# A change to a kernel

A Trainium2 kernel in raw Bass. Each change is traced through the code before it is run; then its result is given, and at the end why.

## The inputs

From the reference program:

~~~python
D_MODEL = 1024
BATCH = 1
SEQ = 512
DEPTH = 1
MIX_DIM = D_MODEL
RWKV_HEADS = 8
RWKV_HEAD_DIM = 64
RWKV_DIM = RWKV_HEADS * RWKV_HEAD_DIM
LORA_W = 64
LORA_A = 64
LORA_G = 128
DIFF_HEADS = 4
DIFF_HEAD_DIM = 64
DIFF_DIM = DIFF_HEADS * 2 * DIFF_HEAD_DIM
RWKV_COLS = 3 * RWKV_DIM + LORA_W + LORA_A + LORA_G
DIFF_COLS = 3 * DIFF_DIM
IN_COLS = RWKV_COLS + DIFF_COLS
Q_BLOCK = 128
D_FF = 2816
CONV_WIDTH = 3
DECAY_SCALE = math.exp(-0.5)
RWKV_LN_EPS = 64e-5
NORM_EPS = 1e-6
SUBLN_EPS = 1e-5
NEG_INF = -1e30
D_CONV = D_MODEL // 2
D_POOL = D_MODEL // 2
D_SC = D_MODEL // 2
CONV_A_K = 31
SC_K = 3
POOL_WINDOWS = (2, 4, 8, 16)
N_POOL_GROUPS = len(POOL_WINDOWS)
POOL_GROUP_DIM = D_POOL // N_POOL_GROUPS
POOL_OUT_DIM = D_MODEL // N_POOL_GROUPS
MAX_WINDOW = max(POOL_WINDOWS)
N_BRANCH = 3
PROJ_SPLITS = (D_CONV, 2 * D_CONV, 2 * D_CONV + D_POOL, 2 * D_CONV + D_POOL + D_SC,
               2 * D_CONV + D_POOL + 2 * D_SC, 2 * D_CONV + D_POOL + 3 * D_SC)
def setup_inputs(seed=0):
    out = dict(first_inputs(seed))
    for name, value in second_inputs(seed + 1).items():
        if name != "x":
            out[name + "_2"] = value
    return out
def setup_inputs(seed=0):
    import zlib
    import numpy as np
    out = dict(_drawn_inputs(seed))
    spreads = {}
    factors = {'k_k': 6.963,
     'ln_x_b': 4.177,
     'lambda_q1': 5.401,
     'conv_b': 2.723,
     'norm_mix_g_2': 3.634,
     'conv_a_b_2': 21.926,
     'ln_a_g_2': 34.076,
     'ln_a_b_2': 30.727,
     'pool_scale_2': 7.391,
     'norm_x_g_2': 8.0,
     'norm_mem_g_2': 8.0,
     'norm_ffn_g_2': 4.288,
     'b_rg_2': 29.867,
     'b_re_2': 49.485,
     'norm_f_g_2': 7.901}
    for name, (base, spread) in spreads.items():
        noise = np.random.default_rng([zlib.crc32(name.encode()), seed]).standard_normal(out[name].shape)
        drawn = base * np.exp(spread * noise) if base else spread * noise
        out[name] = __import__('jax').numpy.asarray(drawn.astype(out[name].dtype))
    for name, factor in factors.items():
        out[name] = (out[name] * factor).astype(out[name].dtype)
    return out
~~~

## The kernel

This version passes the check below. Parts that the changes do not touch are left out, as marked.

~~~python
import math
from contextlib import ExitStack
import concourse.bass as bass
from concourse import mybir
F32 = mybir.dt.float32
F32R = mybir.dt.float32r
ALU = mybir.AluOpType
ACT = mybir.ActivationFunctionType
AX = mybir.AxisListType
P = 128
D = 1024
S = 512
# ... lines 13 to 67 left out
def build(nc, xT, memT, wstream, params, consts, lora, poolw, normf, out):
    with ExitStack() as ctx:
# ... lines 70 to 173 left out
        most = at("most", [2], ar + 57 * KB + 384)
# ... lines 175 to 223 left out
        names = ("lam_dot lora_act at_sc at_mx at_e at_p at_t at_te at_o at_sq at_ss at_sd at_done rk_up rk_upg "
# ... lines 225 to 230 left out
                 "f_toke f_mask f_count f_flag f_g f_idx f_tx f_xh f_xl f_silu f_hid f_ht f_hh f_hl f_y f_ye "
# ... lines 232 to 342 left out
        def _(pe):
# ... lines 344 to 662 left out
                    block_tiles(n + 1 + x, t + 4 + 2 * x, (n + 1 + x) % RING, (t + 4 + 2 * x) % 4)
                    pooled(4 * q + x)
            for b in range(4):
                n, t = B0["gate"] + 10 + b, T0["gate"] + 24 + 2 * b
                block_tiles(n, t, n % RING, t % 4)
                if b == 0:
                    pe.wait_ge(s["la_in"], 1)
                    mm(mb[:, 0, :], ones, sqa[:, :], start=True, stop=True).then_inc(s["la_mu"], 1)
                elif b == 1:
                    pe.wait_ge(s["la_sum"], 4)
                    for x in range(TT):
                        last = mm(mb[:, 1, x:x + 1], sqa[:, x * P:(x + 1) * P], ones[:, 0:1], start=True,
                                  stop=True)
                    last.then_inc(s["la_var"], 1)
                elif b == 2:
                    pe.wait_ge(s["la_rr"], 1)
                    for y in range(TT):
                        last = mm(mb[:, 1, y * P:(y + 1) * P], hn[:, y:y + 1].to_broadcast([P, P]), ident,
                                  start=True, stop=True)
                    last.then_inc(s["la_sp"], 1)
            for b in range(2):
                half_tiles(B0["gate"] + 14 + b, T0["gate"] + 32 + 4 * b, (AH, AL), None if b else s["ac_ready"])
            stage_blocks("o", 1, (s["mg_ready"], KT + 1))
            norm_sums(5, 2)
            stage_blocks("o", 1, None, start=1)
            norm_spread(5, 2)
            stage_blocks("o", 2, None, start=2)
            stage_blocks("kv", 4, (s["mem_ready"], 1), (MH, ML), ns=N_MEM)
            for b in range(4, 8):
                token_tiles(B0["kv"] + b, T0["kv"] + 2 * b, (MH, ML), ((0,), (1,)))
            norm(6)
            stage_blocks("q", 4, (xn_ready, 25))
            def x_scores(u):
                h, i = divmod(u, TT)
                pe.wait_ge(evac, T0["q"] + 8)
                if u >= 3:
                    pe.wait_ge(s["xs_e"], u - 2)
                for k in range(2):
                    last = mm(x_bank(u), QX[:, 2 * h + k, i * P:(i + 1) * P], KX[:, 2 * h + k, :],
                              start=(k == 0), stop=(k == 1))
                last.then_inc(s["xs_sc"], 1)
            def x_turn(u):
                pe.wait_ge(s["xs_p"], u + 1)
                if u >= 2:
                    pe.wait_ge(s["xs_te"], u - 1)
                for j in range(2):
                    last = nc.tensor.transpose(mb[:, 2 + u % 2, j * P:(j + 1) * P], PX[:, u % 2, j * P:(j + 1) * P],
                                               ident)
                last.then_inc(s["xs_t"], 1)
            def x_out(h):
                pe.wait_ge(s["xs_te"], TT * (h + 1))
                if h:
                    pe.wait_ge(s["xs_done"], 2 * h)
                for v in range(2):
                    for j in range(2):
                        last = mm(acc[:, v, :], VX[:, j, h * 256 + v * P:h * 256 + (v + 1) * P], PTx[:, j, :],
                                  start=(j == 0), stop=(j == 1))
                    last.then_inc(s["xs_o"], 1)
            x_scores(0)
            x_scores(1)
            for u in range(4 * TT):
                if u + 2 < 4 * TT:
                    x_scores(u + 2)
                x_turn(u)
                if u % TT == TT - 1:
                    x_out(u // TT)
            def router(k):
                pe.wait_ge(s["rx_lo"], k + 1)
                return mm3(mb[:, 2, :], (wrh[:, k, :], wrl[:, k, :]), (XRH[:, k, :], XRL[:, k, :]), k == 0, k == KT - 1)
            for b in range(4):
                stage_blocks("xo", 1, (s["xs_done"], 1) if b == 0 else None, start=b)
                if b:
                    router(2 * b - 2)
                    router(2 * b - 1)
            router(6)
            router(7).then_inc(s["rt_lg"], 1)
            norm_sums(7)
            pe.wait_ge(s["rt_exp"], 1)
            pe.wait_ge(evac, T0["xo"] + 8)
            for t in range(TT):
                last = nc.tensor.transpose(acc[:, t, 0:P], LGT[:, t * P:(t + 1) * P], ident)
            last.then_inc(s["rt_lg"], 1)
            def spread_gate(i, e):
                pe.wait_ge(s["f_g"], i + 1)
                if not isinstance(i, int) or 4 * i + e >= 2:
                    if isinstance(i, int) or e >= 2:
                        pe.wait_ge(s["hid_ready"], i * 8 + (22 + 2 * (e - 1)))
                for t in range(TT):
                    last = mm(mb[:, 2 + e % 2, t * P:(t + 1) * P], gcur[:, t, e:e + 1].to_broadcast([P, P]), ident,
                              start=True, stop=True)
                last.then_inc(s["f_ht"], 1)
            def slot_rows(g):
                for e in range(4):
                    if e == 0 or g == 0:
                        pe.wait_ge(s["f_g"], 4 * g + (e + 1 if g == 0 else 4))
                    if g == 0 and e >= 2:
                        pe.wait_ge(s["f_idx"], e - 1)
                    for t in range(TT):
                        last = mm(mb[:, e % 2 if g == 0 else 1, 8 * g + 2 * e:8 * g + 2 * e + 2], G1[:, t, e, :],
                                  tokr[:, t, :], start=(t == 0), stop=(t == TT - 1))
                    if g == 0:
                        last.then_inc(s["f_count"], 1)
                if g:
                    last.then_inc(s["f_count"], 4)
            def turn_slots(i, e):
                pe.wait_ge(s[f"in_row{e}"], i * 16 + 16)
                pair = 0 if isinstance(i, int) and (i, e) == (0, 1) else 2
                if not isinstance(i, int) or (i, e) > (0, 1):
                    pe.wait_ge(s["f_xl"], i * 8 + 2 * e)
                for k in range(KT):
                    last = nc.tensor.transpose(acc[:, pair + k // 4, (k % 4) * P:(k % 4 + 1) * P],
                                               XSL[:, e, k * P:(k + 1) * P], ident)
                last.then_inc(s["f_tx"], 1)
            def turn_rows(q):
                t, half = q // 2, q % 2
                for k in range(4):
                    last = nc.tensor.transpose(acc[:, 2 + q % 2, k * P:(k + 1) * P],
                                               XT[:, 4 * half + k, t * P:(t + 1) * P], ident)
                last.then_inc(s["f_tok"], 1)
            def gathered(i, first=False, last_group=False):
                n0, t0 = B0["moe"], T0["moe"]
                if first:
                    pe.wait_ge(s["f_xl"], 4)
                def turn_hidden(b):
                    pe.wait_ge(s["f_hid"], i * 8 + (b + 1))
                    if b >= 2:
                        pe.wait_ge(s["f_hl"], i * 8 + (b - 1))
                    else:
                        pe.wait_ge(s["f_ye"], i * 8 + 1)
                    nc.tensor.transpose(mb[:, 2 + b % 2, 0:P], tmp[:, b % 2, P:2 * P], ident).then_inc(s["f_ht"], 1)
                for b in range(8):
                    pe.wait_ge(split_done, i * 12 + (n0 + b + 1))
                    if b >= 2:
                        pe.wait_ge(s["f_hid"], i * 8 + (b - 1))
                    e, slot = b // 2, (n0 + b) % RING
                    for k in range(KT):
                        if b % 2 == 0 and k % 4 == 0:
                            pe.wait_ge(s["f_xl"], i * 8 + (2 * e + k // 4 + 1))
                        last = mm3(acc[:, b % 2, 0:2 * P],
                                   (XH[:, k, e * P:(e + 1) * P], XL[:, k, e * P:(e + 1) * P]),
                                   (wh[:, slot, k].rearrange("p a b -> p (a b)"),
                                    wl[:, slot, k].rearrange("p a b -> p (a b)")), k == 0, k == KT - 1)
                    last.then_inc(acc_ready, 2)
                    if b:
                        turn_hidden(b - 1)
                    if first and b < 4:
                        turn_slots(b // 2, (2 + b) % 4)
                    elif b % 2 and not last_group:
                        turn_slots(i + 1, e)
                    if first and b in (5, 7):
                        slot_rows(2 + b // 7)
                    if b % 2 and last_group:
                        for q in (b - 1, b):
                            pe.wait_ge(s["f_toke"], 8 + max(0, q - 1))
                            turn_rows(q)
                turn_hidden(7)
                if first:
                    pe.wait_ge(s["f_idx"], 16)
                for b in range(4):
                    slot = (n0 + 8 + b) % RING
                    pe.wait_ge(split_done, i * 12 + (n0 + 8 + b + 1))
                    for e in range(4):
                        if b >= 2 and e % 2 == 0:
                            pe.wait_ge(s["f_ye"], i * 8 + (2 * (b - 2) + e // 2 + 2))
                        for x in (2 * e, 2 * e + 1):
                            if b == 0:
                                pe.wait_ge(s["f_hl"], i * 8 + (x + 1))
# ... lines 830 to 877 left out
            def link(ins):
                chain_n[0] += 1
                ins.then_inc(achain, 1)
                act.wait_ge(achain, chain_n[0])
# ... lines 882 to 1305 left out
        def _(dve):
            v = nc.vector
            state = {"sem": dchain, "base": 0, "n": 0}
            def link(ins):
                state["n"] += 1
                ins.then_inc(state["sem"], 1)
                dve.wait_ge(state["sem"], state["base"] + state["n"])
# ... lines 1313 to 1592 left out
            def group(name, i, hidden, last=False):
# ... lines 1594 to 1602 left out
                else:
                    gsrc = gateg[:, :, :, :].rearrange("p g t e -> p (g t e)")
                    src = gsrc[:, 16 * i:16 * i + 16] if not loop_i else gsrc[:, bass.ds(i * 16, 16)]
                    v.tensor_copy(gcur[:, :, :].rearrange("p t e -> p (t e)"), src).then_inc(s["f_g"], 1)
# ... lines 1607 to 1905 left out
            def place_first():
                link(v.tensor_copy(pcur[:, :, :], posn[:, 0]))
                for e in range(5):
                    if e < 4:
                        v.tensor_tensor(G1[:, :, e, :], cs("count").unsqueeze(1).to_broadcast([P, TT, P]),
                                        pcur[:, :, e:e + 1].to_broadcast([P, TT, P]),
                                        ALU.is_equal).then_inc(s["f_g"], 1)
                    if e:
                        dve.wait_ge(s["f_count"], e + 1)
                        v.tensor_copy(rows_in[:, e - 1:e], mb[:, (e - 1) % 2, 2 * e - 2:2 * e - 1]).then_inc(s["f_idx"], 1)
            def place(g):
                link(v.tensor_copy(pcur[:, :, :], posn[:, g]))
                v.tensor_tensor(G1[:, :, :, :].rearrange("p t e c -> p (t e) c"),
                                cs("count").unsqueeze(1).to_broadcast([P, 16, P]),
                                pcur[:, :, :].rearrange("p t e -> p (t e)").unsqueeze(2).to_broadcast([P, 16, P]),
                                ALU.is_equal).then_inc(s["f_g"], 4)
            def place_rows(g):
                dve.wait_ge(s["f_count"], 4 * g + 5)
                rows = mb[:, 1, 8 * g:8 * g + 8].rearrange("p (e x) -> p e x", x=2)[:, :, 0]
                v.tensor_copy(rows_in[:, 4 * g:4 * g + 4], rows).then_inc(s["f_idx"], 4)
            def find_slots():
                r = lambda j: rt[:, j, :].rearrange("p (t c) -> p t c", t=TT)
                by_e = rt3[:, :, :, :].rearrange("p t g e -> p g t e")
                base = cs("base").rearrange("p (g e) -> p g e", g=4).unsqueeze(2).to_broadcast([P, 4, TT, 4])
                link(v.tensor_tensor(by_e, posn[:, :, :, :], base, ALU.add))
                link(v.tensor_tensor(by_e, by_e, r(5).rearrange("p t g -> p g t").unsqueeze(3).to_broadcast([P, 4, TT, 4]),
                                     ALU.mult))
                link(v.tensor_reduce(r(7), rt3[:, :, :, :].rearrange("p t g e -> p t e g"), AX.X, ALU.add))
                for x, hot in enumerate((15, 18)):
                    link(v.tensor_tensor(r(8), r(7), r(hot), ALU.mult))
                    link(v.tensor_reduce(slot_of[:, x, :], r(8), AX.X, ALU.add))
                v.tensor_copy(rows_out[:, :, :], slot_of[:, :, :]).then_inc(s["f_mask"], 1)
            def slots_lower(i, e):
                pair = 0 if isinstance(i, int) and (i, e) == (0, 1) else 2
                for h in range(2):
                    dve.wait_ge(s["f_xh"], i * 8 + (2 * e + h + 1))
                    dst = slice(4 * h, 4 * h + 4), slice(e * P, (e + 1) * P)
                    v.tensor_tensor(XL[:, dst[0], dst[1]], acc[:, pair + h, :].rearrange("p (k c) -> p k c", k=4),
                                    XH[:, dst[0], dst[1]].bitcast(F32), ALU.subtract).then_inc(s["f_xl"], 1)
            def gathered(i, first=False, last=False):
                def hidden_lower(b):
                    dve.wait_ge(s["f_hh"], i * 8 + (b + 1))
                    v.tensor_tensor(GHL[:, b, :], mb[:, 2 + b % 2, 0:P], GHH[:, b, :].bitcast(F32),
                                    ALU.subtract).then_inc(s["f_hl"], 1)
                for b in range(8):
                    dve.wait_ge(s["f_silu"], i * 8 + (b + 1))
                    v.tensor_tensor(tmp[:, b % 2, P:2 * P], acc[:, b % 2, P:2 * P], tmp[:, b % 2, 0:P],
                                    ALU.mult).then_inc(s["f_hid"], 1)
                    low_moe(b + 3, i)
                    if b:
                        hidden_lower(b - 1)
                    if first and b < 4:
                        slots_lower(b // 2, (2 + b) % 4)
                    elif b % 2 and not last:
                        slots_lower(i + 1, b // 2)
                    if first and b in (4, 6):
                        place(b // 2)
                    if first and b in (5, 7):
                        place_rows(b // 2)
                low_moe(11, i)
                hidden_lower(7)
                for b in range(3):
                    low_moe(12 + b, i)
            def weighted(h, t):
                dve.wait_ge(s[f"in_row{t}"], 32 * h + 96)
                c = slice(h * S, (h + 1) * S)
                for x in range(2):
                    ins = v.scalar_tensor_tensor(out=XTK[:, t, c], in0=YG[x][:, t, :], scalar=wtwo[:, x, t:t + 1],
                                                 in1=XTK[:, t, c], op0=ALU.mult, op1=ALU.add)
                    if x == 0:
                        link(ins)
                ins.then_inc(s["xf_ready" if h else "f_w"], 1)
            def final(t):
                dve.wait_ge(s["fs_ready"], t + 1)
                link(v.reciprocal(fsd[:, t:t + 1], fsd[:, t:t + 1]))
                v.scalar_tensor_tensor(out=XTK[:, t, :], in0=XTK[:, t, :], scalar=fsd[:, t:t + 1], in1=NF[:, :],
                                       op0=ALU.mult, op1=ALU.mult).then_inc(s["final_ready"], 1)
            norm_recip(7)
            route()
            dve.wait_ge(s["f_count"], 1)
# ... lines 1986 to 1992 stand in the diff
            crowded = dve.value_load(flag[0:1, 0:1])
            place(1)
            place_rows(1)
            find_slots()
            slots_lower(0, 0)
            slots_lower(0, 1)
            dve.wait_ge(in_rest, 64)
            with dve.If(crowded > 0):
                dve.wait_ge(s["stored"], 16 * TT)
                v.nop().then_inc(s["f_idx"], 8)
                for g in range(4):
                    for e in range(4):
                        dve.wait_ge(s[f"in_row{e}"], 16 * g + 16)
                    if g < 3:
                        v.nop().then_inc(s["f_tx"], 4 if g else 2)
                v.nop().then_inc(s["y_out0"], 16 * 4)
                v.nop().then_inc(s["y_out1"], 16 * 4)
                for h in range(2):
                    for t in range(TT):
                        dve.wait_ge(s[f"in_row{t}"], 32 * h + 96)
                    if h == 0:
                        v.nop().then_inc(s["f_w"], TT)
                operand(7, "norm_ffn")
                loop(3, 16 + 8, lambda i: group("moe", i, 8))
                group("moe", 3, 8, last=True)
                for t in range(TT):
                    final(t)
            with dve.Else():
                before = dict(state)
                state.update(sem=s["fchain"], base=0, n=0)
                gathered(0, first=True)
                with dve.Fori(1, 3) as i:
                    gathered(i)
                gathered(3, last=True)
                for t in range(TT):
                    weighted(0, t)
                for t in range(TT):
                    weighted(1, t)
                    if t:
                        final(t - 1)
                final(TT - 1)
                state.update(before)
def pack(inputs):
    import numpy as np
    g = {n: np.asarray(a) for n, a in inputs.items()}
    W = {n: g[n][0] for n in ("w_in", "w_out", "w_up", "w_down", "w_in_2", "w_a_out_2", "w_c_out_2", "w_o_2",
                              "w_xq_2", "w_xkv_2", "w_xo_2", "w_e_gate_2", "w_e_up_2", "w_e_down_2")}
    def tile(w, c):
        t = w[:, c:c + P].reshape(-1, P, P).transpose(1, 0, 2)
        if t.shape[1] < KT:
            t = np.concatenate([t, np.zeros((P, KT - t.shape[1], P), t.dtype)], axis=1)
        return t
    tiles = []
    order = [12 * P, 13 * P] + [c * P for c in (4, 5, 6, 7, 0, 1, 2, 3, 8, 9, 10, 11)] \
        + [c * P for c in range(14, 26)]
    tiles += [tile(W["w_in"], c) for c in order]
    tiles += [tile(W["w_out"], m * P) for m in range(KT)]
    for a, b in ((0, 8), (8, 16), (16, 22)):
        for h in range(a, b):
            tiles += [tile(W["w_up"], h * P), tile(W["w_up"], D_FF + h * P)]
        tiles += [tile(W["w_down"][a * P:b * P], m * P) for m in range(KT)]
    w2 = W["w_in_2"]
    for c in range(4):
        tiles += [tile(w2, c * P), tile(w2, 512 + c * P)]
    for c in range(4):
        tiles += [tile(w2, o + c * P) for o in (2560, 1536, 2048)]
    tiles += [tile(w2, 1024 + c * P) for c in range(4)]
    def pair(w, m):
        return np.concatenate([tile(w, m * P)[:, :4], tile(w, (m + 1) * P)[:, :4]], axis=1)
    for q in range(2):
        tiles += [pair(W["w_c_out_2"], 4 * q), pair(W["w_c_out_2"], 4 * q + 2)]
        for m in range(4 * q, 4 * q + 4):
            tiles += [tile(w2, 3072 + x * D + m * P) for x in (2, 1)]
    tiles += [tile(w2, 3072 + m * P) for m in range(KT)]
    tiles += [pair(W["w_a_out_2"], m) for m in range(0, KT, 2)]
    tiles += [tile(W["w_o_2"], m * P) for m in range(KT)]
    tiles += [tile(W["w_xkv_2"], m * P) for m in range(2 * KT)]
    tiles += [tile(W["w_xq_2"], m * P) for m in range(KT)]
    tiles += [tile(W["w_xo_2"], m * P) for m in range(KT)]
    down = W["w_e_down_2"].reshape(-1, D)
# ... lines 2073 to 2146 left out
~~~

## The check

Each version is built for the chip and then run in the instruction-level simulator with its race detector on. The run must end, and the outputs must be finite and agree with the reference within bounds. A version can fail by a data race, a semaphore race, a deadlock, NaN or inf, wrong values, a read of memory that it has not written, or a refusal by the build. The simulator fills memory that was never written with NaN and refuses most reads of bytes that still belong to an earlier tile.

## Change 1, to the kernel above

~~~diff
--- before.py
+++ after.py
@@ -1986,7 +1986,7 @@
             v.tensor_tensor(posn[:, :, :, :], mb[:, 0, 0:TT * 16].rearrange("p (t g e) -> p g t e", t=TT, g=4),
                             chosen[:, :, :, :].bitcast(F32), ALU.mult)
             link(v.tensor_reduce(most[:, 0:1], mb[:, 0, TT * 16:TT * 16 + 16], AX.X, ALU.max))
-            link(v.tensor_scalar(most[:, 1:2], most[:, 0:1], P + 0.5, None, ALU.is_gt))
+            link(v.tensor_scalar(most[:, 1:2], most[:, 0:1], 0.5, None, ALU.is_gt))
             v.tensor_copy(flag[:, :], most[:, 1:2]).then_inc(s["f_flag"], 1)
             place_first()
             dve.wait_ge(s["f_flag"], 1)
~~~

### Trace

1. The diff has one hunk, in the DVE route code after `route()`. The second operand of `is_gt` that fills `most[:, 1:2]` falls from `P + 0.5` = 128.5 to 0.5. `most[:, 0:1]`, PSUM bank `mb[:, 0]`, `flag`, `f_flag` and every shape stay as they were.

2. What does the flag become? `most[:, 0:1]` is a max over 16 columns, `TT * 16` to `TT * 16 + 16` of bank 0, evidently the per-expert token counts. With 512 tokens placed, some count is at least 1, so the compare gives 1. `flag` is 1 and `crowded = dve.value_load(flag[0:1, 0:1])` is 1. `dve.If(crowded > 0)` is taken every time, and `gathered`, `weighted` and the loop `Fori(1, 3)` never run. Operand legality is unchanged, since only an immediate differs.

3. Is skipping the gathered path wrong in value? The taken branch runs `operand(7, "norm_ffn")`, four `group("moe", i, 8)` and `final(t)`. This is the dense form over all 16 experts, gated by `gateg`. Non-chosen gates should be zero, so the sum is mathematically the same. No value fault appears here.

4. Do the nop increments balance? `place_first` adds 4 to `f_idx`, `place_rows(1)` adds 4, and the nop adds 8, giving 16. That matches `wait_ge(s["f_idx"], 16)` and four groups of gathers. On `f_tx`, two turns before the branch give 2. The nops then add 2, 4 and 4, reaching 4, 8 and 12. `in_row{e}` is awaited at 16, 32, 48 and 64, and later at 96 and 128. `y_out0` and `y_out1` gain 64 each. The consumers on the DMA-issuing side are left out. The printed counts are consistent, so no deadlock is visible.

5. The semaphores shared by common code and the dense branch come next. `f_g` before the branch: `place_first` runs e = 0..3 with `.then_inc(s["f_g"], 1)`, giving 4. `place(1)` ends in `.then_inc(s["f_g"], 4)`, giving 8. Both stand above `dve.If`, so `f_g` is 8 at entry.

6. The dense branch uses the same semaphore. DVE in `group` does `v.tensor_copy(gcur...).then_inc(s["f_g"], 1)`, taking it to 9, 10, 11 and 12 for i = 0..3. PE in `spread_gate(i, e)` does `pe.wait_ge(s["f_g"], i + 1)`, asking for 1, 2, 3 and 4, then reads `gcur[:, t, e:e + 1]`. All four thresholds are already met by the placement increments, so this wait orders nothing against the `gcur` copies.

7. Could `i` be offset so that the wait is right? The other wait in the helper is `hid_ready >= i * 8 + (22 + 2 * (e - 1))`. For i = 0, e = 2 it is 24, meaning 22 earlier FFN hidden blocks plus the two of expert 0. So i counts from 0 and the target really is i + 1.

8. Could another wait carry the order? For i = 0 and e = 0 or 1, no `hid_ready` wait applies. For i = 1, e = 0 no `hid_ready` wait applies either: `i` is then a loop value, not an `int`, and `e >= 2` is false. For the first group, `operand(7, ...)` also precedes the copy, so waiting on the operand proves nothing about `gcur`. The PE and DVE dense bodies are partly left out, and a weight-split wait there might give accidental cover. Nothing printed does. The Trainium skill's overview says engines run in parallel and synchronise only through semaphores.

9. Would this be a semaphore race instead? All printed `f_g` increments come from DVE in order, with no printed clear, so the mismatch shows on the SBUF bytes of `gcur`: a DVE write beside a PE read. A stale read could also give NaN or wrong gates, but the access conflict comes first.

10. Does the version before the change already take this branch? It would if some expert had more than 128 tokens. The average is 1024 / 16 = 64 if each token picks two experts, as `hot` 15 and 18 suggest. The enlarged `b_re_2` could skew this, and the counts cannot be formed from the printed lines. If it did, the change would do nothing and the version would pass.

11. Weighing: the change forces the dense fallback. Its mathematics and nop counts look sound, but the gate-spread wait on `f_g` is stale by 8. The likely first failure is an unordered access to `gcur`. Left-out waits, or inputs that were already crowded, are the main ways to a pass.

Verdict before the run: it fails with a data race (chance of passing: 36 in 100).

### Result

The version read memory that it had not written, or went out of bounds.

~~~text
RuntimeError: Attempt to read data for sbuf tensor gcur_105 (id: 62) accessed memory that's uninitialized
~~~

## Trying a fix

Steps 5 and 6 found it: `gcur_105` is read uninitialized because `spread_gate` waits for `f_g` at `i + 1`, already met by the eight placement increments. The target must be `i + 9`; the forced branch only exposes it, and offsetting this one wait leaves the placement waits intact.

~~~diff
--- before.py
+++ after.py
@@ -744,5 +744,5 @@
             last.then_inc(s["rt_lg"], 1)
             def spread_gate(i, e):
-                pe.wait_ge(s["f_g"], i + 1)
+                pe.wait_ge(s["f_g"], i + 9)
                 if not isinstance(i, int) or 4 * i + e >= 2:
                     if isinstance(i, int) or e >= 2:
~~~

The dense copies into `gcur` raise `f_g` to 9, 10, 11 and 12, so `i + 9` names the copy of group `i`, and the earlier placement work on the same engine precedes it. A deadlock would follow if left-out code made that copy wait for the same spread, which is unlikely. The larger risk is another stale count in the left-out dense branch, hidden until now by the early stop. Chance of passing: 66 in 100.

The patched version passed the check.

The run confirms that with `i + 9` the forced dense branch reads `gcur` only after its copy and ends with values within bounds; the patched version was not run on a chip. The later stale count that the forecast feared did not show. The patch cures the fault and gives up nothing of the change; PE waits only for the copy it reads. No other printed wait needs mending.

## Why change 1 failed

A wait for a count orders a read after a write only if the earlier increments of that semaphore cannot meet it alone. The rule follows from the code's counts, together with the Trainium skill's overview: engines run in parallel and synchronise only through semaphores. Before the change the dense branch was most likely not taken, so the short target in `spread_gate` was never tested.

A chip would be exposed too: nothing printed makes PE await the copy, so the gates could be whatever those bytes hold (not run).

The trace in hindsight. Steps 5 to 8 reached the real cause, with the right counts for `f_g`. The slip is in steps 9 and 11, which turned it into "an unordered access to `gcur`". Step 9 mentioned a stale read or NaN, then asserted "the access conflict comes first" without testing it for i = 0. Before the first `v.tensor_copy(gcur[:, :, :]...` no printed line writes `gcur`, so PE can arrive with the bytes never written, and the check lists a read of unwritten memory as a failure of its own. Asking who writes `gcur` before its first read would have pointed there.

Step 10 left open whether the earlier kernel already took the branch. The failing run shows that the change did something: with `P + 0.5`, the passing run most likely had no count above 128. Step 8's hope of accidental cover did not hold. Step 3's view of the dense values and step 4's nop counts are borne out by the patched version, which ran that branch to a pass.

To carry over. When a change forces a branch that earlier runs did not take, add up each shared semaphore at the branch's entry and compare it with the branch's wait targets. Where the first wait is already met, ask whether another wait orders the read after the write, and whether its buffer has any writer before that read; if neither, and the reader can arrive before the write, expect an uninitialised read when it arrives first.
